# Starting the gathered-token value sums before the value phase: gelu placement, weight product, row fetch pacing and sum schedule

A Trainium2 kernel in raw Bass, reviewed for correctness before it was run.

## The reference

~~~python
import jax, jax.numpy as jnp
from jax import lax
import numpy as np
D_MODEL = 1024
BATCH = 1
SEQ = 512
DEPTH = 1
DEC_BATCH = 1
DEC_SEQ = 32
PAST_LEN = 512
CHUNK = 64
MIX_WIDTH = D_MODEL
WIDTH_A = MIX_WIDTH // 2
WIDTH_B = MIX_WIDTH - WIDTH_A
IN_COLS = 3 * WIDTH_A + 2 * WIDTH_B
CONV_A = 3
CONV_B = 31
N_KEYS = 128
N_EXPERTS = N_KEYS * N_KEYS
PEER_HEADS = 8
PEER_TOPK = 16
D_KEY = 128
PEER_BLOCK = 128
EPS = 1e-6
kernel_name = 'hymba_style_conv_hybrid_peer_stream_step'
def rmsnorm(x, g):
    xf = x.astype(jnp.float32)
    y = xf * lax.rsqrt(jnp.mean(xf * xf, axis=-1, keepdims=True) + EPS)
    return (y * g.astype(jnp.float32)).astype(x.dtype)
def layernorm(x, g, b):
    xf = x.astype(jnp.float32)
    mu = jnp.mean(xf, axis=-1, keepdims=True)
    xc = xf - mu
    y = xc * lax.rsqrt(jnp.mean(xc * xc, axis=-1, keepdims=True) + EPS)
    return (y * g.astype(jnp.float32) + b.astype(jnp.float32)).astype(x.dtype)
def causal_dwconv(hist, x, w):
    k = w.shape[0]
    xp = jnp.concatenate([hist.astype(x.dtype), x], axis=1)
    y = lax.conv_general_dilated(xp, w[:, None, :].astype(x.dtype), window_strides=(1,), padding='VALID',
                                 dimension_numbers=('NWC', 'WIO', 'NWC'), feature_group_count=x.shape[-1])
    return y, xp[:, -(k - 1):]
def token_mixers(xn, hist_a, hist_b, w_in, conv_a_w, conv_b_w, conv_b_b, conv_norm_g, conv_norm_b,
                 out_norm_a_g, out_norm_b_g, w_out):
    proj = jnp.einsum('bld,de->ble', xn, w_in)
    h_a, c_a, b_a, v_b, g_b = jnp.split(
        proj, [WIDTH_A, 2 * WIDTH_A, 3 * WIDTH_A, 3 * WIDTH_A + WIDTH_B], axis=-1)
    conv_out_a, new_a = causal_dwconv(hist_a, c_a * h_a, conv_a_w)
    y_a = rmsnorm(b_a * conv_out_a, out_norm_a_g)
    glu = v_b * jax.nn.sigmoid(g_b)
    conv_out_b, new_b = causal_dwconv(hist_b, glu, conv_b_w)
    z = jax.nn.silu(layernorm(conv_out_b + conv_b_b.astype(glu.dtype), conv_norm_g, conv_norm_b))
    y_b = rmsnorm(z, out_norm_b_g)
    y = jnp.einsum('ble,ed->bld', jnp.concatenate([y_a, y_b], axis=-1), w_out)
    return y, new_a, new_b
def peer_tokens(xt, w_q, sub_keys, u_experts, v_experts):
    q = jnp.einsum('td,de->te', xt, w_q).reshape(xt.shape[0], PEER_HEADS, 2, D_KEY)
    s = jnp.einsum('thpc,hpkc->thpk', q, sub_keys).astype(jnp.float32)
    s1, i1 = lax.top_k(s[:, :, 0], PEER_TOPK)
    s2, i2 = lax.top_k(s[:, :, 1], PEER_TOPK)
    cand = (s1[..., :, None] + s2[..., None, :]).reshape(xt.shape[0], PEER_HEADS, PEER_TOPK * PEER_TOPK)
    top_s, j = lax.top_k(cand, PEER_TOPK)
    e = (jnp.take_along_axis(i1, j // PEER_TOPK, axis=-1) * N_KEYS
         + jnp.take_along_axis(i2, j % PEER_TOPK, axis=-1))
    gate = jax.nn.softmax(top_s, axis=-1).astype(xt.dtype)
    u = jnp.take(u_experts, e, axis=0)
    v = jnp.take(v_experts, e, axis=0)
    act = jax.nn.gelu(jnp.einsum('td,thkd->thk', xt, u), approximate=False)
    return jnp.einsum('thk,thkd->td', gate * act, v)
def peer(xn, w_q, sub_keys, u_experts, v_experts):
    n, l, d = xn.shape
    t = n * l
    xt = xn.reshape(t, d)
    fn = lambda blk: peer_tokens(blk, w_q, sub_keys, u_experts, v_experts)
    if t % PEER_BLOCK == 0 and t > PEER_BLOCK:
        out = lax.map(fn, xt.reshape(t // PEER_BLOCK, PEER_BLOCK, d)).reshape(t, d)
    else:
        out = fn(xt)
    return out.reshape(n, l, d)
def trunk(x, hist_a, hist_b, norm_mix_g, w_in, conv_a_w, conv_b_w, conv_b_b, conv_norm_g, conv_norm_b,
          out_norm_a_g, out_norm_b_g, w_out, norm_ffn_g, w_q, sub_keys, u_experts, v_experts, final_norm_g):
    new_a, new_b = [], []
    for layer in range(DEPTH):
        y, ha, hb = token_mixers(rmsnorm(x, norm_mix_g[layer]), hist_a[layer], hist_b[layer], w_in[layer],
                                 conv_a_w[layer], conv_b_w[layer], conv_b_b[layer], conv_norm_g[layer],
                                 conv_norm_b[layer], out_norm_a_g[layer], out_norm_b_g[layer], w_out[layer])
        h = x + y
        x = h + peer(rmsnorm(h, norm_ffn_g[layer]), w_q[layer], sub_keys[layer], u_experts[layer], v_experts[layer])
        new_a.append(ha)
        new_b.append(hb)
    return rmsnorm(x, final_norm_g), jnp.stack(new_a), jnp.stack(new_b)
def setup_inputs(seed: int = 0) -> dict:
    key = jax.random.key(seed)
    ks = jax.random.split(key, 20)
    f32 = jnp.float32
    def nrm(k, shape, scale):
        return jax.random.normal(k, shape, f32) * scale
    def gain(k, shape):
        return 1.0 + 0.05 * jax.random.normal(k, shape, f32)
    return {
        'x_prompt': nrm(ks[0], (BATCH, SEQ, D_MODEL), 1.0),
        'x_sample': nrm(ks[1], (DEC_BATCH, DEC_SEQ, D_MODEL), 1.0),
        'cache_conv_a': nrm(ks[2], (DEPTH, DEC_BATCH, CONV_A - 1, WIDTH_A), 1.0),
        'cache_conv_b': nrm(ks[3], (DEPTH, DEC_BATCH, CONV_B - 1, WIDTH_B), 1.0),
        'norm_mix_g': gain(ks[4], (DEPTH, D_MODEL)),
        'w_in': nrm(ks[5], (DEPTH, D_MODEL, IN_COLS), D_MODEL ** -0.5),
        'conv_a_w': nrm(ks[6], (DEPTH, CONV_A, WIDTH_A), CONV_A ** -0.5),
        'conv_b_w': nrm(ks[7], (DEPTH, CONV_B, WIDTH_B), CONV_B ** -0.5),
        'conv_b_b': nrm(ks[8], (DEPTH, WIDTH_B), 0.02),
        'conv_norm_g': gain(ks[9], (DEPTH, WIDTH_B)),
        'conv_norm_b': nrm(ks[10], (DEPTH, WIDTH_B), 0.02),
        'out_norm_a_g': gain(ks[11], (DEPTH, WIDTH_A)),
        'out_norm_b_g': gain(ks[12], (DEPTH, WIDTH_B)),
        'w_out': nrm(ks[13], (DEPTH, MIX_WIDTH, D_MODEL), MIX_WIDTH ** -0.5),
        'norm_ffn_g': gain(ks[14], (DEPTH, D_MODEL)),
        'w_q': nrm(ks[15], (DEPTH, D_MODEL, PEER_HEADS * 2 * D_KEY), D_MODEL ** -0.5),
        'sub_keys': nrm(ks[16], (DEPTH, PEER_HEADS, 2, N_KEYS, D_KEY), D_KEY ** -0.5),
        'u_experts': nrm(ks[17], (DEPTH, N_EXPERTS, D_MODEL), D_MODEL ** -0.5),
        'v_experts': nrm(ks[18], (DEPTH, N_EXPERTS, D_MODEL), PEER_HEADS ** -0.5),
        'final_norm_g': gain(ks[19], (D_MODEL,)),
    }
def reference(x_prompt, x_sample, cache_conv_a, cache_conv_b, norm_mix_g, w_in, conv_a_w, conv_b_w, conv_b_b,
              conv_norm_g, conv_norm_b, out_norm_a_g, out_norm_b_g, w_out, norm_ffn_g, w_q, sub_keys,
              u_experts, v_experts, final_norm_g):
    zeros_a = jnp.zeros((DEPTH, x_prompt.shape[0], CONV_A - 1, WIDTH_A), x_prompt.dtype)
    zeros_b = jnp.zeros((DEPTH, x_prompt.shape[0], CONV_B - 1, WIDTH_B), x_prompt.dtype)
    y_prompt, conv_a_prompt, conv_b_prompt = trunk(
        x_prompt, zeros_a, zeros_b, norm_mix_g, w_in, conv_a_w, conv_b_w, conv_b_b, conv_norm_g, conv_norm_b,
        out_norm_a_g, out_norm_b_g, w_out, norm_ffn_g, w_q, sub_keys, u_experts, v_experts, final_norm_g)
    y_sample, conv_a_sample, conv_b_sample = trunk(
        x_sample, cache_conv_a, cache_conv_b, norm_mix_g, w_in, conv_a_w, conv_b_w, conv_b_b, conv_norm_g,
        conv_norm_b, out_norm_a_g, out_norm_b_g, w_out, norm_ffn_g, w_q, sub_keys, u_experts, v_experts,
        final_norm_g)
    return (y_prompt, y_sample, conv_a_prompt, conv_b_prompt, conv_a_sample, conv_b_sample)
_drawn_inputs = setup_inputs
def setup_inputs(seed=0):
    import zlib
    import numpy as np
    out = dict(_drawn_inputs(seed))
    spreads = {}
    factors = {'conv_norm_b': 3.316}
    for name, (base, spread) in spreads.items():
        noise = np.random.default_rng([zlib.crc32(name.encode()), seed]).standard_normal(out[name].shape)
        drawn = base * np.exp(spread * noise) if base else spread * noise
        out[name] = __import__('jax').numpy.asarray(drawn.astype(out[name].dtype))
    for name, factor in factors.items():
        out[name] = (out[name] * factor).astype(out[name].dtype)
    return out
~~~

## The kernel before

This version passed the check below.

Parts that the change does not touch are left out, as marked.

~~~python
from contextlib import ExitStack
import concourse.bass as bass
from concourse import mybir
F32 = mybir.dt.float32
F32R = mybir.dt.float32r
U32 = mybir.dt.uint32
I32 = mybir.dt.int32
F16 = mybir.dt.float16
ALU = mybir.AluOpType
ACT = mybir.ActivationFunctionType
AX_X = mybir.AxisListType.X
P = 128
D = 1024
KC = D // P
T_PROMPT, T_SAMPLE = 512, 32
T = T_PROMPT + T_SAMPLE
HALF = T // 2
WIDTH = 512
WC = WIDTH // P
TAPS_A, TAPS_B = 3, 31
HIST_A, HIST_B = TAPS_A - 1, TAPS_B - 1
PAD_A = 2 * HIST_A + T
PAD_B = 2 * HIST_B + T
HEADS, TOPK, NKEYS = 8, 16, 128
TILES = (T + P - 1) // P
EPS = 1e-6
POOL_Y = 3
Y_PIECES = ((POOL_Y, 5), (0, 2), (5, 7), (2, POOL_Y), (7, KC))
POOL_SQ = 3
SQ_X = KC - POOL_SQ
SQ_H = SQ_X + 3 * WC
SQ_Y = SQ_H + KC + 2
XQ = 4
RING = 4
N_IN, N_OUT, N_Q = 5 * WC, KC, 2 * HEADS
N_U = NKEYS
N_V = NKEYS
GROUP = 8
GROUPS = N_V // GROUP
QUARTER = 4
OUTPUTS = 2 * KC
FIRST_OUT = N_IN
FIRST_Q = FIRST_OUT + N_OUT
FIRST_U = FIRST_Q + N_Q
FIRST_V = FIRST_U + N_U
N_UNITS = FIRST_V + N_V
GATE_UP = 2.0 ** 14
GATHERED = 128
DENSE = T - GATHERED
DHALF = DENSE // 2
TILE_AT = tuple(t * P for t in range(TILES - 1)) + (DENSE,)
DTILES = TILES - 1
GT = 32
GTS = DENSE // GT
BATCH = 4
BATCHES = GT // BATCH
U_BEFORE = 14
U_AFTER = N_U // RING - U_BEFORE - GTS
LOW_LAP = FIRST_V // RING
SLOTS = HEADS * TOPK
ROWS_RING = 8
EARLY_HEADS = 1
DOTS_A_HEAD = 5
DOTS_A_GROUP = 6
DOTS_EARLY = (HEADS - EARLY_HEADS) * DOTS_A_HEAD
DOTS_BEFORE = DOTS_EARLY + GTS * DOTS_A_GROUP
FIRST_SUM, LAST_SUM = 3, N_V - 8
AHEAD = 3
def sums_until(v):
    return SLOTS * (min(max(v + 1, FIRST_SUM), LAST_SUM) - FIRST_SUM) // (LAST_SUM - FIRST_SUM)
def fetched_by(u):
    n = u - FIRST_U - 8
    if n < -2:
        return 0
    heads = DOTS_A_HEAD * max(7 * n // (RING * U_BEFORE - 6), 0)
    groups = DOTS_A_GROUP * max(u - FIRST_U - RING * U_BEFORE - 2, 0) // RING
    return min(min(heads, DOTS_EARLY) + groups, SLOTS) + ROWS_RING
PARAMS = {}
N_PARAMS = 0
for _name, _n in (("mix_g", KC), ("ffn_g", KC), ("final_g", KC), ("conv_a_w", WC * TAPS_A),
                  ("conv_b_w", WC * TAPS_B), ("conv_b_b", WC), ("conv_norm_g", WC), ("conv_norm_b", WC),
                  ("out_a_g", WC), ("out_b_g", WC), ("hist_a", WC * HIST_A), ("hist_b", WC * HIST_B)):
    PARAMS[_name] = N_PARAMS
    N_PARAMS += _n
CACHE_A = WC * 2 * HIST_A
N_CACHE = CACHE_A + WC * 2 * HIST_B
def build(nc, stream, x_t, params, sub_keys, u_rows, v_rows, final_g, y_t, y_rows, caches):
    gates_dram = nc.dram_tensor("gates_dram", (GTS, P, NKEYS, GT), F32, kind="Internal").ap()
    acts_dram = nc.dram_tensor("acts_dram", (N_U, P, DENSE), F32, kind="Internal").ap()
    with ExitStack() as ctx:
        def sb_in(stack, name, shape, dt=F32):
            return stack.enter_context(nc.sbuf_tensor(name, shape, dt))
        def sb(name, shape, dt=F32):
            return sb_in(ctx, name, shape, dt)
        def sem(name):
            return ctx.enter_context(nc.semaphore(name))
        par = sb("par", [P, N_PARAMS])
        hid = sb("hid", [P, KC, T])
        moving = ExitStack()
        mov_hi = sb_in(moving, "mov_hi", [P, KC, T], F32R)
        mov_lo = sb_in(moving, "mov_lo", [P, KC, T], F32R)
        moving.close()
        y_all = sb("y_all", [P, KC, T])
        sq_all = sb("sq_all", [P, KC, T])
        raw = sb("raw", [P, RING, KC * P])
        w_hi = sb("w_hi", [P, RING, KC * P], F32R)
        w_lo = sb("w_lo", [P, RING, KC * P], F32R)
        ones = sb("ones", [P, P])
        eps = sb("eps", [P, 1])
        iota_i = sb("iota_i", [P, P], I32)
        ident = sb("ident", [P, P])
        ident_half = sb("ident_half", [P, P], F16)
        twice_iota = sb("twice_iota", [P, P, 2], F16)
        std = sb("std", [P, T])
        rstd = sb("rstd", [P, T])
        cache_out = sb("cache_out", [P, N_CACHE])
        mixer = ExitStack()
        proj = sb_in(mixer, "proj", [P, N_IN, T])
        pad_a = sb_in(mixer, "pad_a", [P, WC, PAD_A])
        pad_b = sb_in(mixer, "pad_b", [P, WC, PAD_B])
        conv = sb_in(mixer, "conv", [P, PAD_B])
        nrm = sb_in(mixer, "nrm", [P, KC, T])
        sq = sb_in(mixer, "sq", [P, KC, T])
        mixer.close()
        act_ring = sb("act_ring", [P, 2, DENSE])
        gate = sb("gate", [P, TILES * HEADS, TOPK])
        sums = sb("sums", [P, D])
        queries = ExitStack()
        q_ring = sb_in(queries, "q_ring", [P, RING, T])
        keys = sb_in(queries, "keys", [P, 2 * HEADS, NKEYS])
        scores_g = sb_in(queries, "scores_g", [P, HEADS, 2 * NKEYS])
        x_rows_in = sb_in(queries, "x_rows_in", [P, D])
        queries.close()
        rows = sb("rows", [P, ROWS_RING, D])
        expert = sb("expert", [P, SLOTS], U32)
        dots = sb("dots", [P, SLOTS])
        gelu = sb("gelu", [P, SLOTS])
        weight = sb("weight", [P, SLOTS])
        row_sum = sb("row_sum", [P, 1])
        row_std = sb("row_std", [P, 1])
        row_rstd = sb("row_rstd", [P, 1])
        route = ExitStack()
        ij = sb_in(route, "ij", [P, 2, TILES, HEADS, TOPK], F16)
        gate_parts = sb_in(route, "gate_parts", [P, 2, DTILES, HEADS, TOPK], F16)
        tops = sb_in(route, "tops", [P, TILES * HEADS, TOPK])
        gate_sum = sb_in(route, "gate_sum", [P, TILES * HEADS])
        topk = ExitStack()
        scores = sb_in(topk, "scores", [P, HEADS, DTILES, 2 * NKEYS])
        pair = sb_in(topk, "pair", [P, DTILES, TOPK, TOPK])
        best = sb_in(topk, "best", [P, DTILES, 2, TOPK])
        best_at = sb_in(topk, "best_at", [P, DTILES, 2, TOPK], U32)
        placed = sb_in(topk, "placed", [P, DTILES, 2, TOPK])
        pair_at = sb_in(topk, "pair_at", [P, DTILES, TOPK], U32)
        topk.close()
        build_g = ExitStack()
# ... lines 156 to 163 left out
        acts_in = sb_in(values, "acts_in", [P, 2, QUARTER, DENSE])
        gates_in = sb_in(values, "gates_in", [P, 2, GTS, GROUP, GT])
        prod = sb_in(values, "prod", [P, 2, DENSE])
        prod_hi = sb_in(values, "prod_hi", [P, RING, DENSE], F32R)
# ... lines 168 to 171 left out
        ps_unit = ctx.enter_context(nc.psum_tensor("ps_unit", [P, 4, 512], F32))
        ps_misc = ctx.enter_context(nc.psum_tensor("ps_misc", [P, 4, 512], F32))
# ... lines 174 to 290 left out
        def _(sp):
# ... lines 292 to 312 left out
            with sp.Fori(1, first_load) as lap:
                for j in range(RING):
                    load(lap, j)
            sp.wait_ge(g_saved[0], 16 * ((GTS + 1) // 2))
            sp.wait_ge(g_saved[1], 16 * (GTS // 2))
            for s in range(2):
                load_gates(s, s)
# ... lines 320 to 346 left out
        def _(pool):
# ... lines 348 to 429 left out
            def fetch(n):
                table, s = (u_rows, v_rows)[n // SLOTS], n % SLOTS
                if n >= ROWS_RING:
                    pool.wait_ge(row_used, n - ROWS_RING + 1)
                nc.gpsimd.indirect_dma_start(
                    out=rows[:, n % ROWS_RING, :], out_offset=None, in_=table,
                    in_offset=bass.IndirectOffsetOnAxis(ap=expert[:, s:s + 1], axis=0),
                ).then_inc(row_in[n % ROWS_RING], 16)
            fetched = 0
            for u in range(FIRST_U, RING * LOW_LAP):
# ... lines 440 to 454 left out
        def _(pe):
            def unit(lap, j, hi, lo, chunk_ready=None):
                u = RING * lap + j
                pe.wait_ge(hi_made, u + 1)
# ... lines 459 to 468 left out
                last.then_inc(unit_done, 1)
            def channel_sum(src, ks, chunks, to, n_sq=None):
                for k in ks:
                    if n_sq is not None:
# ... lines 473 to 509 left out
            def out_unit(group, n):
# ... lines 511 to 515 left out
                for o in range(2):
# ... lines 517 to 519 left out
                    elif q > 3:
                        pe.wait_ge(dve_took, q - 3 if q < 6 else q - 1)
                    out = out_psum(q)
                    for k in range(WC):
# ... lines 524 to 526 left out
                        for m, (w, mov) in enumerate(((w_hi, mov_hi), (w_hi, mov_lo), (w_lo, mov_hi))):
                            for a in range(2):
                                at = (WC * o + k) * P
                                last = nc.tensor.matmul(out[:, a, :], w[:, j, at:at + P],
                                                        mov[:, WC * group + k, a * HALF:(a + 1) * HALF],
                                                        start=(k == 0 and m == 0), stop=(k == WC - 1 and m == 2))
                    last.then_inc(unit_done if o else out_half_done, 1)
            for c in range(WC):
                pe.wait_ge(conv_b_made, c + 1)
# ... lines 536 to 552 left out
            for a in range(2):
                for o in range(2):
                    if a == 0:
                        pe.wait_ge(dve_took, OUTPUTS - 3 + o)
                    for k in range(WC):
                        for m, (w, mov) in enumerate(((w_hi, mov_hi), (w_hi, mov_lo), (w_lo, mov_hi))):
                            at = (WC * o + k) * P
                            last = nc.tensor.matmul(unit_psum(o)[:, a, :], w[:, RING - 1, at:at + P],
                                                    half(mov[:, WC + k], a),
                                                    start=(k == 0 and m == 0), stop=(k == WC - 1 and m == 2))
                    last.then_inc(unit_done if a and o else late_out_done, 1)
            total(sq, 2, (sq_made, SQ_H + KC), 0, (0,))
            total(sq, 3, (sq_made, SQ_H + KC + 2), 0, (1,))
# ... lines 566 to 612 left out
            with pe.Fori(1, N_Q // RING) as lap:
                for j in range(RING):
# ... lines 615 to 618 left out
                    if j == 2:
                        head_scores(2 * lap, 0)
            def u_unit(lap, j):
                pe.wait_ge(act_took, N_IN + N_Q + RING * lap + j - 1)
                wait_split(pe, FIRST_U // RING + lap, j, False)
                for k in range(KC):
                    for n, (w, m) in enumerate(((w_hi, mov_hi), (w_hi, mov_lo), (w_lo, mov_hi))):
# ... lines 626 to 670 left out
            def value_chunk(k, j, out, part, first=False, last=False):
# ... lines 672 to 674 left out
                return ins
            def value_unit(lap, j, first=False, closing=None):
                value_ready(lap, j)
                for k in range(KC):
                    last = value_chunk(k, j, value_psum(k), slice(0, DENSE), first, last=(k == closing))
                last.then_inc(unit_done, 1)
            pe.wait_ge(act_took, N_IN + N_Q + N_U)
            pe.wait_ge(row_used, SLOTS)
            pe.wait_ge(g_took, BATCHES * GTS)
            for j in range(RING):
                value_unit(0, j, j == 0)
# ... lines 686 to 712 left out
        def _(act):
# ... lines 714 to 835 left out
            for j in range(RING):
                q_unit(0, j, split=j > 0)
                if j == 1:
                    for n, dst in enumerate((x_rows_in, sums)):
                        act.wait_ge(rows_turned, n + 1)
                        nc.scalar.activation(dst[:].rearrange("p (b n) -> p b n", b=2), ps_misc[:, 2 * n:2 * n + 2, :],
# ... lines 842 to 851 left out
            def spill(lap, j):
                act.wait_ge(act_took, N_IN + N_Q + RING * lap + j + 1)
                dst = acts_dram[bass.ds(RING * lap + j, 1)].rearrange("a p t -> p (a t)")
                act.dma_start(dst, act_ring[:, j % 2]).then_inc(act_saved[j], 16)
            def u_unit(lap, j, first=False, between=None):
                split_high(FIRST_U // RING + lap, j + 2)
                if not first:
                    act.wait_ge(act_saved[(j + 2) % RING], 16 * (lap + j // 2))
                if between:
                    between()
                act.wait_ge(unit_done, FIRST_U + RING * lap + j + 1)
                nc.scalar.activation(act_ring[:, j % 2], dense_psum(j), ACT.Gelu).then_inc(act_took, 1)
                spill(lap, j)
            for u in range(RING):
                u_unit(0, u, first=u < 2)
                if u == 0:
                    take_scores(HEADS - 1)
                    act.wait_ge(rows_in_made, 2)
                    act.wait_ge(scores_took, HEADS)
                    act.wait_ge(act_took, N_IN + N_Q)
                    nc.scalar.activation(x_rows, x_rows_in[:], ACT.Copy).then_inc(rows_placed, 1)
            def exponents(n, t0, t1):
                act.wait_ge(shifted, n + 1)
                nc.scalar.activation(gate[:, t0 * HEADS:t1 * HEADS], gate[:, t0 * HEADS:t1 * HEADS],
                                     ACT.Exp).then_inc(exp_made, 1)
            for lap in range(1, U_BEFORE - 1):
                for j in range(RING):
                    u_unit(lap, j)
                    if lap == 1 and j == 0:
                        exponents(0, DTILES, TILES)
            exponents(1, 0, DTILES)
            for j in range(RING):
                u_unit(U_BEFORE - 1, j)
            def take_gates(tg, s, b):
                act.wait_ge(g_done, BATCHES * tg + b + 1)
                nc.scalar.activation(gates[:, s, :, BATCH * b:BATCH * (b + 1)].rearrange("p i t -> p t i"),
                                     ps_misc[:, b % 2, :].rearrange("p (t i) -> p t i", t=BATCH),
                                     ACT.Copy, scale=1.0 / GATE_UP).then_inc(g_took, 1)
            def gate_group(tg):
                s = tg % 2
                for j in range(RING):
                    def between():
                        if j == 0 and tg > 1:
                            act.wait_ge(g_saved[s], 16 * (tg // 2))
                        take_gates(tg, s, 2 * j)
                        take_gates(tg, s, 2 * j + 1)
                    u_unit(U_BEFORE + tg, j, between=between)
                act.wait_ge(g_took, BATCHES * (tg + 1))
                act.dma_start(gates_dram[tg], gates[:, s]).then_inc(g_saved[s], 16)
            for tg in range(GTS):
                gate_group(tg)
            def product_high(v):
                act.wait_ge(prod_made, v + 1)
                if v >= RING:
                    act.wait_ge(unit_done, FIRST_V + v - RING + 1)
                nc.scalar.activation(prod_hi[:, v % RING], prod[:, v % 2], ACT.Copy).then_inc(prod_hi_made, 1)
            for lap in range(N_U // RING - U_AFTER, N_U // RING):
                for j in range(RING):
                    u_unit(lap, j)
                    if lap == N_U // RING - 1 and j < AHEAD:
                        product_high(j)
            act.wait_ge(unit_done, FIRST_V)
            for v in range(N_V):
                if v < N_V - 2:
                    split_high(FIRST_V // RING, v + 2)
                if v < N_V - AHEAD:
                    product_high(v + AHEAD)
                if v == 0:
                    act.wait_ge(row_used, SLOTS)
                    nc.scalar.activation(gelu[:], dots[:], ACT.Gelu).then_inc(gelu_made, 1)
                if v == LAST_SUM + 2:
                    act.wait_ge(row_sum_made, 1)
                    nc.scalar.activation(row_std[:], row_sum[:], ACT.Sqrt, bias=eps[:],
                                         scale=1.0 / D).then_inc(row_std_made, 1)
            for k in range(KC - 1):
                act.wait_ge(dve_took, OUTPUTS + k + 1)
                nc.scalar.activation(sq_f[:, k], hid[:, k, 0:DENSE], ACT.Square).then_inc(sq_made, 1)
                if k < POOL_Y:
                    nc.scalar.activation(y_sb[:, k], hid[:, k, 0:DENSE], ACT.Copy,
                                         scale=par_col("final_g", k)).then_inc(y_gained, 1)
            for a in range(2):
                act.wait_ge(late_took, a + 1)
                nc.scalar.activation(dhalf(sq_f[:, KC - 1], a), dhalf(hid[:, KC - 1], a), ACT.Square).then_inc(sq_made, 1)
                act.wait_ge(sum_done, 8 + a)
                nc.scalar.activation(dhalf(std[:], a), ps_unit[:, 2 + a, 0:DHALF], ACT.Sqrt, bias=eps[:],
                                     scale=1.0 / D).then_inc(std_made, 1)
            for a in range(2):
                for k0, k1 in Y_PIECES:
                    if k0 < POOL_Y:
                        act.wait_ge(y_made_pool, POOL_Y * a + k1)
                    else:
                        act.wait_ge(y_made, (KC - POOL_Y) * a + k1 - POOL_Y)
                    act.dma_start(y_t[:, k0:k1, a * DHALF:(a + 1) * DHALF],
                                  y_sb[:, k0:k1, a * DHALF:(a + 1) * DHALF]).then_inc(y_saved, 16)
        @block.vector
        def _(dve):
            count = {"n": 0, "loop": 0}
            def step(ins):
                ins.then_inc(dve_step, 1)
                count["n"] += 1
            def settle():
                dve.wait_ge(dve_step, count["n"] + count["loop"])
            def settle_for_max():
                settle()
                dve.sem_inc(dve_step, 1)
                count["n"] += 1
            def mov_low(n0, k, src, gain):
                dve.wait_ge(mov_hi_made, n0 + 1)
                nc.vector.scalar_tensor_tensor(out=mov_lo[:, k], in0=src, scalar=gain, in1=mov_hi[:, k].bitcast(F32),
                                               op0=ALU.mult, op1=ALU.subtract).then_inc(mov_lo_made, 1)
            def add_square(squares, k, n_sq=None):
                if n_sq:
                    dve.wait_ge(sq_made, n_sq)
                settle()
                ins = nc.vector.tensor_tensor(squares[:, 0], squares[:, 0], squares[:, k], ALU.add)
                if k == KC - 2:
                    ins.then_inc(sq_added, 1)
                else:
                    step(ins)
            def reciprocal(n, out):
# ... lines 972 to 984 left out
            for k in range(1, KC - 1):
                if k < SQ_X:
                    dve.wait_ge(sq_made, k + 1)
                else:
                    dve.wait_ge(x_sq_made, k + 1 - SQ_X)
                add_square(sq, k)
            reciprocal(1, rstd[:])
            dve.wait_ge(pads_ready, 1)
            def conv_b(c):
                n = HIST_B + T
                def tap(k, at=0, m=n):
                    return pad_b[:, c, at + k:at + k + m], par_col("conv_b_w", c * TAPS_B + k)
                sums = (conv[:, 0:n], odd_sum[:, 0:n])
                step(nc.vector.tensor_scalar(sums[0], *tap(0), par_col("conv_b_b", c), ALU.mult, ALU.add))
                step(nc.vector.tensor_scalar(sums[1], *tap(1), None, ALU.mult))
                for k in range(2, TAPS_B - 1):
                    x, w = tap(k)
                    dve.wait_ge(dve_step, count["n"] - 1)
                    step(nc.vector.scalar_tensor_tensor(out=sums[k % 2], in0=x, scalar=w, in1=sums[k % 2],
                                                        op0=ALU.mult, op1=ALU.add))
                settle()
                step(nc.vector.tensor_tensor(sums[0], sums[0], sums[1], ALU.add))
                settle()
                for at, to, m in ((0, 0, T_PROMPT), (T_PROMPT + HIST_B, T_PROMPT, T_SAMPLE)):
# ... lines 1009 to 1050 left out
            def add_output(q, factor):
# ... lines 1052 to 1056 left out
                k = q % KC
                nc.vector.tensor_tensor(halves(part[q % 2]), out_psum(q), halves(factor), ALU.mult).then_inc(dve_took, 1)
                dve.wait_ge(dve_took, q + 1)
                ins = nc.vector.tensor_tensor(hid[:, k], hid[:, k], part[q % 2], ALU.add)
# ... lines 1061 to 1067 left out
            for c in range(WC):
                nc.vector.tensor_tensor(proj[:, 2 * c], proj[:, 2 * c], rstd[:], ALU.mult).then_inc(scaled_b, 1)
            reciprocal(3, rstd_a)
            dve.wait_ge(rstd_made, 3)
# ... lines 1072 to 1106 left out
            for a in range(2):
# ... lines 1108 to 1110 left out
                for k in range(KC):
                    nc.vector.scalar_tensor_tensor(out=half(nrm[:, k], a), in0=half(hid[:, k], a),
                                                   scalar=par_col("ffn_g", k), in1=half(rstd[:], a),
                                                   op0=ALU.mult, op1=ALU.mult).then_inc(nrm_made, 1)
                    if k % 2:
                        dve.wait_ge(mov_hi_made, (2 + a) * KC + k)
# ... lines 1117 to 1126 left out
            LOWEST = -3.0e38
            def dot(n):
                dve.wait_ge(row_in[n % ROWS_RING], 16 * (n // ROWS_RING + 1))
                if n == 0:
                    dve.wait_ge(rows_placed, 1)
                nc.vector.tensor_tensor_reduce(out=rows[:, n % ROWS_RING, :], in0=rows[:, n % ROWS_RING, :], in1=x_rows,
                                               scale=1.0, scalar=0.0, op0=ALU.mult, op1=ALU.add,
                                               accum_out=dots[:, n:n + 1]).then_inc(row_used, 1)
            def add_row(s):
                n = SLOTS + s
                dve.wait_ge(row_in[n % ROWS_RING], 16 * (n // ROWS_RING + 1))
                dve.wait_ge(row_used, n)
                nc.vector.scalar_tensor_tensor(out=sums[:], in0=rows[:, n % ROWS_RING, :], scalar=weight[:, s:s + 1],
                                               in1=sums[:], op0=ALU.mult, op1=ALU.add).then_inc(row_used, 1)
            def best_pairs(head, source, t0, n_t, between=lambda at: None):
                tiles = range(n_t)
                rows_of = [(t, s) for t in tiles for s in range(2)]
# ... lines 1144 to 1210 left out
            def soften(n, t0, t1):
                part = gate[:, t0 * HEADS:t1 * HEADS]
                tops_of, sums_of = tops[:, t0 * HEADS:t1 * HEADS], gate_sum[:, t0 * HEADS:t1 * HEADS]
                rows_of = [P, (t1 - t0) * HEADS, TOPK]
                nc.vector.tensor_tensor(part, tops_of, tops_of[:, :, 0:1].broadcast_to(rows_of),
                                        ALU.subtract).then_inc(shifted, 1)
# ... lines 1217 to 1221 left out
                nc.vector.tensor_tensor(part, part, sums_of.unsqueeze(2).broadcast_to(rows_of),
                                        ALU.mult).then_inc(gate_made, 1)
            def dense_pairs(head, between=lambda at: None):
                dve.wait_ge(scores_took, head + 1)
                best_pairs(head, scores[:, head], 0, DTILES, between)
            dve.wait_ge(scores_g_took, 1)
            step(nc.vector.tensor_scalar(place, iota_i[:, 0:TOPK], 2.0 * NKEYS, None, ALU.mult))
            for head in range(HEADS):
                dve.wait_ge(scores_g_took, head + 1)
                best_pairs(head, scores_g[:, head:head + 1], DTILES, 1)
                if head == 3:
                    for early in range(EARLY_HEADS):
                        dense_pairs(early)
            nc.vector.scalar_tensor_tensor(
                out=expert[:], in0=ij[:, 0, DTILES].rearrange("p h k -> p (h k)"), scalar=float(NKEYS),
                in1=ij[:, 1, DTILES].rearrange("p h k -> p (h k)"), op0=ALU.mult, op1=ALU.add).then_inc(expert_made, 1)
            soften(0, DTILES, TILES)
            def dots_of(head, at):
                first = DOTS_A_HEAD * (head - EARLY_HEADS)
                for n in range(first + DOTS_A_HEAD * at // 3, first + DOTS_A_HEAD * (at + 1) // 3):
                    dot(n)
            for head in range(EARLY_HEADS, HEADS):
                dense_pairs(head, lambda at: dots_of(head, at))
            soften(1, 0, DTILES)
            dense_gate = gate[:, 0:DTILES * HEADS].rearrange("p (t h) k -> p t h k", h=HEADS)
            dve.wait_ge(gate_made, 2)
            step(nc.vector.tensor_scalar(gate_parts[:, 0], dense_gate, GATE_UP, None, ALU.mult))
            settle()
            nc.vector.scalar_tensor_tensor(out=gate_parts[:, 1], in0=dense_gate, scalar=GATE_UP, in1=gate_parts[:, 0],
                                           op0=ALU.mult, op1=ALU.subtract).then_inc(parts_made, 1)
            dve.wait_ge(turned, 4)
            def split_low(u):
                lap, j = u // RING, u % RING
                dve.wait_ge(raw_in[j], 16 * (lap + 1))
                dve.wait_ge(hi_made, u + 1)
                dve.wait_ge(unit_done, u - RING + 1)
                nc.vector.tensor_tensor(w_lo[:, j, :], raw[:, j, :], w_hi[:, j, :].bitcast(F32),
                                        ALU.subtract).then_inc(low_made, 1)
            def hot_batch(n):
                s = n % 2
                if n > 1:
                    dve.wait_ge(g_done, n - 1)
                hots = [P, BATCH // 2, P, 2]
                def by_token(m):
                    at = by_slot(m, BATCH * n, BATCH * (n + 1)).rearrange("p (g x) -> p g x", x=2)
                    return at.unsqueeze(2).broadcast_to(hots)
                keys_of = twice_iota[:].unsqueeze(1).broadcast_to(hots)
                step(nc.vector.tensor_tensor(hot_i[:, s], by_token(0), keys_of, ALU.is_equal))
                nc.vector.tensor_tensor(hot_j[:, s], by_token(1), keys_of, ALU.is_equal)
                settle()
                nc.vector.tensor_tensor(gated_hi[:, s], hot_i[:, s], by_token(2), ALU.mult)
                nc.vector.tensor_tensor(gated_lo[:, s], hot_i[:, s], by_token(3), ALU.mult).then_inc(hot_made, 1)
            done = [DOTS_EARLY]
            def dots_to(n):
                while done[0] < n:
                    dot(done[0])
                    done[0] += 1
            for tg in range(GTS):
                for b in range(BATCHES):
                    hot_batch(BATCHES * tg + b)
                    dots_to(min(DOTS_EARLY + DOTS_A_GROUP * tg + DOTS_A_GROUP * (b + 1) // BATCHES, SLOTS))
            def product(v):
                q, g = v // QUARTER, v // GROUP
                if v % QUARTER == 0:
                    dve.wait_ge(acts_back[q % 2], 16 * (q // 2 + 1))
                if v % GROUP == 0:
                    dve.wait_ge(gates_back[g % 2], 16 * (g // 2 + 1))
                if v > 1:
                    dve.wait_ge(prod_lo_made, v - 1)
                nc.vector.tensor_tensor(prod[:, v % 2].rearrange("p (g t) -> p g t", g=GTS),
                                        acts_in[:, q % 2, v % QUARTER].rearrange("p (g t) -> p g t", g=GTS),
                                        gates_in[:, g % 2, :, v % GROUP, :], ALU.mult).then_inc(prod_made, 1)
            def product_low(v):
                dve.wait_ge(prod_hi_made, v + 1)
                if v >= RING:
                    dve.wait_ge(unit_done, FIRST_V + v - RING + 1)
                nc.vector.tensor_tensor(prod_lo[:, v % RING], prod[:, v % 2], prod_hi[:, v % RING].bitcast(F32),
                                        ALU.subtract).then_inc(prod_lo_made, 1)
            dots_to(SLOTS)
            for v in range(AHEAD):
                product(v)
                if v:
                    product_low(v - 1)
            product_low(AHEAD - 1)
            split_low(FIRST_V)
            split_low(FIRST_V + 1)
            def split_next(u):
                if u + 2 < N_UNITS:
                    split_low(u + 2)
            summed = 0
            for v in range(N_V):
                if v < N_V - AHEAD:
                    product(v + AHEAD)
                if v == FIRST_SUM - 1:
                    dve.wait_ge(gelu_made, 1)
                    dve.wait_ge(gate_made, 2)
                    nc.vector.tensor_tensor(weight[:], gelu[:],
                                            gate[:, DTILES * HEADS:].rearrange("p h k -> p (h k)"),
                                            ALU.mult).then_inc(weight_made, 1)
                    dve.wait_ge(weight_made, 1)
                while summed < sums_until(v):
                    add_row(summed)
                    summed += 1
                split_next(FIRST_V + v)
                if v < N_V - AHEAD:
                    product_low(v + AHEAD)
                if v == LAST_SUM + 1:
                    dve.wait_ge(row_used, 2 * SLOTS)
                    nc.vector.tensor_tensor_reduce(out=rows[:, 0, :], in0=sums[:], in1=sums[:], scale=1.0, scalar=0.0,
                                                   op0=ALU.mult, op1=ALU.add, accum_out=row_sum[:]
                                                   ).then_inc(row_sum_made, 1)
                if v == LAST_SUM + 3:
                    dve.wait_ge(row_std_made, 1)
                    step(nc.vector.reciprocal(row_rstd[:], row_std[:]))
                    settle()
                    dve.wait_ge(gain_in, 16)
                    nc.vector.scalar_tensor_tensor(out=y_rows_sb, in0=sums[:].rearrange("p (k n) -> p k n", k=KC),
                                                   scalar=row_rstd[:], in1=gain_rows, op0=ALU.mult,
                                                   op1=ALU.mult).then_inc(y_rows_made, 1)
            def add_last_square(k):
                dve.wait_ge(sq_made, SQ_Y + k + 1)
                settle()
                ins = nc.vector.tensor_tensor(sq_f[:, 0], sq_f[:, 0], sq_f[:, k], ALU.add)
                if k == KC - 2:
                    ins.then_inc(sq_added, 1)
                else:
                    step(ins)
            dve.wait_ge(unit_done, N_UNITS - RING)
            step(nc.vector.tensor_tensor(hid[:, KC - 1, 0:DENSE], hid[:, KC - 1, 0:DENSE], value_psum(KC - 1), ALU.add))
            for k in range(KC - 1):
                dve.wait_ge(chunk_done, k + 1)
                nc.vector.tensor_tensor(hid[:, k, 0:DENSE], hid[:, k, 0:DENSE], value_psum(k),
                                        ALU.add).then_inc(dve_took, 1)
                if k > 1:
                    add_last_square(k - 1)
            add_last_square(KC - 2)
            settle()
            for a in range(2):
                dve.wait_ge(chunk_done, KC + a)
                nc.vector.tensor_tensor(dhalf(hid[:, KC - 1], a), dhalf(hid[:, KC - 1], a),
                                        ps_unit[:, a, 0:DHALF], ALU.add).then_inc(late_took, 1)
            dve.wait_ge(dve_took, OUTPUTS + KC - 1)
            dve.wait_ge(late_took, 2)
            for a in range(2):
                dve.wait_ge(std_made, 7 + a)
                nc.vector.reciprocal(dhalf(rstd[:], a), dhalf(std[:], a)).then_inc(rstd_made, 1)
                dve.wait_ge(rstd_made, 7 + a)
                for k in range(POOL_Y, KC):
                    nc.vector.scalar_tensor_tensor(out=dhalf(y_sb[:, k], a), in0=dhalf(hid[:, k], a),
                                                   scalar=par_col("final_g", k), in1=dhalf(rstd[:], a),
                                                   op0=ALU.mult, op1=ALU.mult).then_inc(y_made, 1)
def kernel(x_prompt, x_sample, cache_conv_a, cache_conv_b, norm_mix_g, w_in, conv_a_w, conv_b_w, conv_b_b,
           conv_norm_g, conv_norm_b, out_norm_a_g, out_norm_b_g, w_out, norm_ffn_g, w_q, sub_keys, u_experts,
# ... lines 1375 to 1378 left out
    def columns(w):
        w = np.asarray(w).reshape(KC, P, -1, P)
        return w.transpose(2, 1, 0, 3).reshape(-1, P, KC * P)
    def per_channel(a, chunks):
        a = np.asarray(a).reshape(chunks, P, -1)
        return a.transpose(1, 0, 2).reshape(P, -1)
    w_in_units = columns(w_in[0])
    order = [n * WC + c for c in range(WC) for n in (3, 4)] + [n * WC + c for c in range(WC) for n in (0, 1, 2)]
# ... lines 1387 to 1393 left out
    params = np.concatenate([
# ... lines 1395 to 1398 left out
        per_channel(np.asarray(cache_conv_a[0, 0]).T, WC), per_channel(np.asarray(cache_conv_b[0, 0]).T, WC)], axis=1)
    keys = np.ascontiguousarray(np.asarray(sub_keys[0]).transpose(3, 0, 1, 2).reshape(P, 2 * HEADS, NKEYS))
    gain_rows = np.ascontiguousarray(np.broadcast_to(np.asarray(final_norm_g), (P, D)))
    arrays = {"stream": stream, "x_t": x_t, "params": np.ascontiguousarray(params), "sub_keys": keys,
# ... lines 1403 to 1405 left out
    ins = [nc.dram_tensor(name, a.shape, mybir.dt.from_np(a.dtype), kind="ExternalInput").ap()
           for name, a in arrays.items()]
    y_t = nc.dram_tensor("y_t", (P, KC, DENSE), F32, kind="ExternalOutput").ap()
    y_rows = nc.dram_tensor("y_rows", (GATHERED, D), F32, kind="ExternalOutput").ap()
    caches = nc.dram_tensor("caches", (P, N_CACHE), F32, kind="ExternalOutput").ap()
# ... lines 1411 to 1419 left out
~~~

## The change

The change starts the weighted sum of gathered value rows earlier, so that the vector engine carries less of it during the value units. The gelu of the 128 gathered dots moves from the start of the value phase into lap 30 of the expert-score units. The slot weights and the first 12 row additions then run right after the last dot and before the first products. The Pool prefetch schedule is extended so that those rows arrive in time, and the remaining 116 additions are spread over the value units.

~~~diff
--- before.py
+++ after.py
@@ -64,18 +64,22 @@
 DOTS_A_GROUP = 6
 DOTS_EARLY = (HEADS - EARLY_HEADS) * DOTS_A_HEAD
 DOTS_BEFORE = DOTS_EARLY + GTS * DOTS_A_GROUP
 FIRST_SUM, LAST_SUM = 3, N_V - 8
+EARLY_SUMS = 12
+GELU_LAP = U_BEFORE + GTS + 3
 AHEAD = 3
 def sums_until(v):
-    return SLOTS * (min(max(v + 1, FIRST_SUM), LAST_SUM) - FIRST_SUM) // (LAST_SUM - FIRST_SUM)
+    n = min(max(v + 1, FIRST_SUM), LAST_SUM) - FIRST_SUM
+    return EARLY_SUMS + (SLOTS - EARLY_SUMS) * n // (LAST_SUM - FIRST_SUM)
 def fetched_by(u):
     n = u - FIRST_U - 8
     if n < -2:
         return 0
     heads = DOTS_A_HEAD * max(7 * n // (RING * U_BEFORE - 6), 0)
     groups = DOTS_A_GROUP * max(u - FIRST_U - RING * U_BEFORE - 2, 0) // RING
-    return min(min(heads, DOTS_EARLY) + groups, SLOTS) + ROWS_RING
+    sums = 3 * max(u - FIRST_U - RING * GELU_LAP - 2, 0) // 2
+    return min(min(heads, DOTS_EARLY) + groups, SLOTS) + ROWS_RING + min(sums, EARLY_SUMS)
 PARAMS = {}
 N_PARAMS = 0
 for _name, _n in (("mix_g", KC), ("ffn_g", KC), ("final_g", KC), ("conv_a_w", WC * TAPS_A),
                   ("conv_b_w", WC * TAPS_B), ("conv_b_b", WC), ("conv_norm_g", WC), ("conv_norm_b", WC),
@@ -904,22 +908,22 @@
                 act.wait_ge(prod_made, v + 1)
                 if v >= RING:
                     act.wait_ge(unit_done, FIRST_V + v - RING + 1)
                 nc.scalar.activation(prod_hi[:, v % RING], prod[:, v % 2], ACT.Copy).then_inc(prod_hi_made, 1)
+            def gelu_of_dots():
+                act.wait_ge(row_used, SLOTS)
+                nc.scalar.activation(gelu[:], dots[:], ACT.Gelu).then_inc(gelu_made, 1)
             for lap in range(N_U // RING - U_AFTER, N_U // RING):
                 for j in range(RING):
-                    u_unit(lap, j)
+                    u_unit(lap, j, between=gelu_of_dots if (lap, j) == (GELU_LAP, 0) else None)
                     if lap == N_U // RING - 1 and j < AHEAD:
                         product_high(j)
             act.wait_ge(unit_done, FIRST_V)
             for v in range(N_V):
                 if v < N_V - 2:
                     split_high(FIRST_V // RING, v + 2)
                 if v < N_V - AHEAD:
                     product_high(v + AHEAD)
-                if v == 0:
-                    act.wait_ge(row_used, SLOTS)
-                    nc.scalar.activation(gelu[:], dots[:], ACT.Gelu).then_inc(gelu_made, 1)
                 if v == LAST_SUM + 2:
                     act.wait_ge(row_sum_made, 1)
                     nc.scalar.activation(row_std[:], row_sum[:], ACT.Sqrt, bias=eps[:],
                                          scale=1.0 / D).then_inc(row_std_made, 1)
@@ -1297,8 +1301,15 @@
                     dve.wait_ge(unit_done, FIRST_V + v - RING + 1)
                 nc.vector.tensor_tensor(prod_lo[:, v % RING], prod[:, v % 2], prod_hi[:, v % RING].bitcast(F32),
                                         ALU.subtract).then_inc(prod_lo_made, 1)
             dots_to(SLOTS)
+            dve.wait_ge(gelu_made, 1)
+            dve.wait_ge(gate_made, 2)
+            nc.vector.tensor_tensor(weight[:], gelu[:], gate[:, DTILES * HEADS:].rearrange("p h k -> p (h k)"),
+                                    ALU.mult).then_inc(weight_made, 1)
+            dve.wait_ge(weight_made, 1)
+            for s in range(EARLY_SUMS):
+                add_row(s)
             for v in range(AHEAD):
                 product(v)
                 if v:
                     product_low(v - 1)
@@ -1307,19 +1318,12 @@
             split_low(FIRST_V + 1)
             def split_next(u):
                 if u + 2 < N_UNITS:
                     split_low(u + 2)
-            summed = 0
+            summed = EARLY_SUMS
             for v in range(N_V):
                 if v < N_V - AHEAD:
                     product(v + AHEAD)
-                if v == FIRST_SUM - 1:
-                    dve.wait_ge(gelu_made, 1)
-                    dve.wait_ge(gate_made, 2)
-                    nc.vector.tensor_tensor(weight[:], gelu[:],
-                                            gate[:, DTILES * HEADS:].rearrange("p h k -> p (h k)"),
-                                            ALU.mult).then_inc(weight_made, 1)
-                    dve.wait_ge(weight_made, 1)
                 while summed < sums_until(v):
                     add_row(summed)
                     summed += 1
                 split_next(FIRST_V + v)
~~~

## The check

The check is the build for the chip, then a run in the instruction-level simulator with its race detector on. The run must end, and the outputs must be finite and agree with the reference within bounds. The ways it can end:

A. it passes
B. a data race: two accesses to the same memory (SBUF, PSUM or DRAM) that nothing orders, a PSUM bank conflict among them
C. a semaphore race: a wait that different increments can meet, or an increment or clear that is not ordered with a wait and can change what the wait sees
D. deadlock or hang: instructions wait on each other for ever, whether the build finds the cycle, the simulator stops, or the run times out
E. NaN or inf turns up in an output or on the way
F. wrong values: finite, but they differ from the reference by more than the check allows
G. a read of memory that was never written or still holds another tile's data, or an access out of bounds
H. the build refuses the kernel: no space, an operand or instruction that the hardware rules do not allow, or a check of the builder such as low-precision accumulation
I. the chip stops the program with an error

## The review, before the run

**Deadlock across ACT, DVE, Pool and PE is the main risk.** The constants are `U_BEFORE` = 14, `GTS` = 13, `U_AFTER` = 5, `GELU_LAP` = 30, `FIRST_U` = 44 and `FIRST_V` = 172. The last ACT loop covers laps 27 to 31, so the gelu is issued exactly once, inside `u_unit(30, 0)`, which is unit 164.

- **ACT waiting on `row_used` ≥ 128.** Before `between()`, ACT has already issued the high split of unit 166.
  - Row 127 is fetched when `fetched_by(u)` reaches 128. With 35 early dots, 85 group dots and 8 ring rows, that is u = 159.
  - Pool's path to u = 159 needs nothing beyond what ACT has already produced.
  - The last hot batches are finished, because `gate_group` drained them by lap 26. `dots_to(SLOTS)` therefore completes without any later ACT work.
- **Pool's new waits.** The `sums` term is 1, 3, 4, 6, 7 at u = 167 to 171, so 143 rows are fetched in that loop.
  - Fetch n waits for `row_used` ≥ n − 7. Row 136 at u = 167 waits for 129, which is `add_row(0)`. Row 142 at u = 171 waits for 135, which is `add_row(6)`.
  - Rows 128 to 135 are fetched by u = 164, so the additions that Pool waits for have their data.
- **DVE's early additions.** `add_row(11)` needs row 139, fetched at u = 169.
  - Pool needs the high split of unit 169 there. ACT issues it in `u_unit(30, 3)`, before its first `product_high(0)` wait, which follows `u_unit(31, 0)`.
  - Unit 168, which `u_unit(31, 0)` needs, requires Pool past u = 168 and hence at most `add_row(2)`. No cycle closes, whether Pool fetches before or after its low split.
- **SP.** Reusing a slot of `acts_in` depends on `product(3)`. That product already followed `split_low(FIRST_V + 1)`, so the raw loads of units 172 and 173 must precede any such wait. Raw unit 169 is earlier still, and delaying `product(0)` behind the additions does not block SP.

**Races.**
- `dots` to gelu: `act.wait_ge(row_used, SLOTS)` covers all 128 dot writes. `row_used` is incremented by DVE only, in order, and cannot pass 128 before `gelu_made`.
- `gelu` and `gate` to `weight`: DVE waits `gelu_made` 1 and `gate_made` 2. The `weight_made` wait covers the same-engine read afterwards.
- `sums`: each `add_row` has `dve.wait_ge(row_used, n)`, so every earlier addition has finished. The initial ACT write is ordered through `rows_in_made`, then `rows_placed`, which `dot(0)` waits for.
- `rows`: the ring wait stands in `fetch`, and each slot has its own `row_in` semaphore. The dots' in-place writes are covered by `row_used`.
- PE still waits `row_used` ≥ 128 before the value units. The early additions and the gelu use no PSUM.
- `gelu`, `weight`, `dots`, `sums` and `expert` are allocated in `ctx`. The stacks opened after them cannot land on them. The 32 KiB `rows` tile covers the 29,184-byte retired query area, so `gelu` and `weight` lie past it.
- Products that reuse the G-building area now come later, still behind `gates_back` and `acts_back`.

**Counts.** `sums_until` starts at 12 and reaches 12 + 116 = 128 at v = 119. `summed` starts at `EARLY_SUMS`, so each slot is added once. `row_used` reaches 256 for the `2 * SLOTS` wait. `gelu_made` and `weight_made` each get one increment, because the old sites are removed.

**Numerics and build.** The order of additions is unchanged, and the operands and shapes are the same as before. The new constants are defined before use.

**Least trusted place.** The body of the Pool loop over u and the code behind it are not shown. It must carry `fetched` on from 143 rather than assume 136. The running variable `fetched = 0` suggests that it does. A second doubt is whether Pool's and DVE's low splits share a semaphore near unit 172, but the change does not loosen their ordering.

Chances: A 89%, B 2%, C 2%, D 4%, E 0.5%, F 1%, G 0.5%, H 0.5%, I 0.5%.

Forecast: A

## The result

The version passed the check. It also gave the right result on a Trainium2 chip.

## An earlier try

An earlier version of this change deadlocked:

~~~text
DeadlockException: Deadlock detected!
simulate(): machine quiescent with 9 timeline(s) still parked — deadlock:
  core 0 I-10262: parked on SemWait { wait: SyncWait { sync_type: semaphore, id: 182, ant_name: Some("row_in7"), wait_mode: sem_ge_imm, wait_value: Some(256), wait_reg: None }, receive_overhead_ns: 7 }
  core 0 I-10264: parked on DeviceAcquire { device: Engine { engine: DVE, component: WAIT_STAGE }, role: OTHER, parts: DeviceParts { mask: 65535, mode: 0 } }
  core 0 I-12127: parked on DeviceAcquire { device: Engine { engine: DVE, component: WAIT_STAGE }, role: OTHER, parts: DeviceParts { mask: 65535, mode: 0 } }
  core 0 I-129: parked on SemWait { wait: SyncWait { sync_type: semaphore, id: 110, ant_name: Some("hi_made"), wait_mode: sem_ge_imm, wait_value: Some(160), wait_reg: None }, receive_overhead_ns: 0 }
  core 0 I-1776: parked on SemWait { wait: SyncWait { sync_type: semaphore, id: 110, ant_name: Some("hi_made"), wait_mode: sem_ge_imm, wait_value: Some(160), wait_reg: None }, receive_overhead_ns: 8 }
[cut]
~~~

From that version to this one:

~~~diff
--- before.py
+++ after.py
@@ -59,20 +59,20 @@
 LOW_LAP = FIRST_V // RING
 SLOTS = HEADS * TOPK
 ROWS_RING = 8
 EARLY_HEADS = 1
 DOTS_A_HEAD = 5
 DOTS_A_GROUP = 6
 DOTS_EARLY = (HEADS - EARLY_HEADS) * DOTS_A_HEAD
 DOTS_BEFORE = DOTS_EARLY + GTS * DOTS_A_GROUP
 FIRST_SUM, LAST_SUM = 3, N_V - 8
-EARLY_SUMS = 24
-GELU_LAP = U_BEFORE + GTS + 1
+EARLY_SUMS = 12
+GELU_LAP = U_BEFORE + GTS + 3
 AHEAD = 3
 def sums_until(v):
     n = min(max(v + 1, FIRST_SUM), LAST_SUM) - FIRST_SUM
     return EARLY_SUMS + (SLOTS - EARLY_SUMS) * n // (LAST_SUM - FIRST_SUM)
 def fetched_by(u):
     n = u - FIRST_U - 8
     if n < -2:
         return 0
     heads = DOTS_A_HEAD * max(7 * n // (RING * U_BEFORE - 6), 0)
~~~

## Which parts matter

Each of these was run through the same check:

- the change without its part at lines 908 to 910 (from `for lap in range(N_U // RING - U_AFTER, N_U // RING):`) of the kernel before: deadlocked ("DeadlockException: Deadlock detected! / simulate(): machine quiescent with 41 timeline(s) still parked — deadlock: /   core 0 I-10262: parked on SemWait { wait: SyncWait { sync_type: semaphore, id: 184, ant_name: Some("gelu_made"), wait_mode: sem_ge_imm, wait_value: Some(1), wait_reg: None }, receive_overhead_ns: 11 }")
- the change without its part at lines 1301 to 1301 (from `for v in range(AHEAD):`) of the kernel before: deadlocked ("DeadlockException: Deadlock detected! / simulate(): machine quiescent with 45 timeline(s) still parked — deadlock: /   core 0 I-10268: parked on SemWait { wait: SyncWait { sync_type: semaphore, id: 168, ant_name: Some("prod_hi_made"), wait_mode: sem_ge_imm, wait_value: Some(1), wait_reg: None }, receive_overhead_ns: 7 }")
- the change without its part at lines 1311 to 1321 (from `summed = 0`) of the kernel before: failed with a data race ("RaceCondition: Single-core race (core 0) / READ(rows) without proper synchronization with prior op WRITE(rows) that updates row_in0 to 304, but this READ only waited on row_in0 >= 288. The prior op is SDMA packets on SWDGE queue 0 (qPoolDynamic) engines 0,1,2,3,4,5,6,7,8,9,10,11,12,13,14,15 (#144 on engine 0). / Prior Instruction I-1897 :  PL DMACopy out=[dt.float32@rows_set:[[8192, 128], [1, 1024]]] in=[dt.float32@v_rows_set:[[1024, 16384], [1, 1024]], dt.uint32@expert_set+16:[[128, 128], [1, 1]], R[Pool_last_index_1895]] queue=qPoolDynamic mode=Copy oo")

## Why

**The risky place is the ACT wait in the middle of the score units.** `gelu_of_dots` runs `act.wait_ge(row_used, SLOTS)` inside `u_unit(30, 0)`, and ACT produces nothing until all 128 dots are done. The last of them, `dot(127)`, waits for `row_in7` to reach 16 × (127 // 8 + 1) = 256. Pool fetches that row in the first trip where `fetched_by(u)` reaches 128: 35 + (6 × 57) // 4 + 8 = 128 at u = 159.

In `u_unit(30, 0)`, `split_high(FIRST_U // RING + lap, j + 2)` comes before `between()`. It splits unit 4 × 41 + 2 = 166, so `hi_made` reaches 167 before ACT stops. Pool can therefore pass trip 159, and the last dot gets its row.

**The earlier try decides this.** With `GELU_LAP` = 28 the same lines give 4 × 39 + 2 = 158, so `hi_made` stops at 159. In ACT's order the gelu wait stands first, and the split of unit 159 follows in `u_unit(28, 1)`. DVE was parked on `row_in7` ≥ 256, which is `dot(127)`, and two timelines were parked on `hi_made` ≥ 160. ACT waits for the dots, the last dot waits for a row fetched in Pool's trip 159, and that trip waits for a split that comes later in ACT's code. The try missed by one unit. Pool's loop body is left out; that its split wait precedes the fetch is inferred from this trace.

**The second bound is on the early additions.** `product_high(0)` follows `u_unit(31, 0)`, whose split is unit 170, so `hi_made` is 171 there. DVE reaches `product(0)` only after `add_row(11)`. That needs row 139, fetched at u = 169, where the total is 140. By u = 170 the total is 142, enough for `add_row(13)`. By this count 24 early additions would stick even with the later lap, and 12 leaves two rows to spare (not run).

**The longer fetch schedule and the early additions depend on each other.** At u = 167 Pool fetches row 136, which waits for `row_used` ≥ 129, that is, `add_row(0)`. Without the block at line 1301, DVE reaches `product_low(0)` first and parks on `prod_hi_made` ≥ 1; its first addition is then `add_row(12)`, later in the value loop, and `add_row(0)` is nowhere in that run. ACT's `product_high(0)` comes after `u_unit(31, 0)`, which needs unit 168 and hence a later Pool trip than the one holding row 136. That run deadlocked with DVE on `prod_hi_made` ≥ 1; Pool's wait is inferred from the code.

**The new schedule must start from the rows already added.** With `summed = 0` kept, `sums_until(0)` is 12, so the first twelve rows are added again. The race report shows a read of `rows` slot 0 known only to have `row_in0` ≥ 288, against the fetch that raises it to 304, which is n = 144, since 16 × (144 // 8 + 1) = 304. In the first pass that fetch is ordered after `add_row(8)`, so the read is a repeat; which repeat, the message does not say.

**The gelu must still be issued.** Without the part at 908 to 910, while the old site stays removed, nothing increments `gelu_made`, and DVE parked on `gelu_made` ≥ 1.

`dve.wait_ge(weight_made, 1)` orders the weights before `add_row(0)`; the Trainium skill's VectorE page says that the pipeline drain alone does not make such a same-engine read safe. No run removed this wait alone.

Speed, values of the two constants beyond the two pairs run, and Pool's exact order inside a trip are not settled.

## On a chip

The version gave the right result on a Trainium2 chip, so the values are confirmed for that run. The simulator's pass alone is no proof for the chip; the ordering here rests on the semaphore waits in the code. Whether the change is faster is shown by nothing above.

## The review in hindsight

The review was right. The deciding step was to place ACT's new wait in the producers' order: "Before `between()`, ACT has already issued the high split of unit 166", set against u = 159 for row 127. The earlier try failed in exactly this comparison, at 158 against 159.

The second step also holds. The review traced row 139 to u = 169 and the split of that unit to `u_unit(30, 3)`, ahead of the first `product_high(0)` wait, and it followed Pool's waits at u = 167 to 171 back to single additions. The deadlock of the run without the early additions fits with those waits binding, though its printed message names only `prod_hi_made`.

It did not say how narrow the second margin is: two more early additions fit by the count, and a third does not. That would have made the estimate for D better founded, but it does not change the forecast. The doubt about `fetched` being carried past 143 lay in lines left out above, and the pass closes it.

## What to carry to other kernels

When a wait is moved earlier in one engine's program, count the last item that the engine has issued before the wait, and compare it with the item that the awaited work needs through every other engine. Here 158 against 159 deadlocked and 166 against 159 passed. When a ring's fetches past its free slots are moved ahead of work that their consumers wait behind, move the consumers that free its slots with them: fetching ahead without the early additions deadlocked. When part of a loop's work is hoisted out, start the loop's counter past it, since repeating the hoisted reads raced with the refilled slots.
